# A change to a kernel

A Trainium2 kernel in raw Bass. Each change is traced through the code before it is run; then its result is given, and at the end why.

## The inputs

From the reference program:

~~~python
D_MODEL = 1024
BATCH = 1
SEQ = 256
DEPTH = 2
N_MIXERS = 2
N_A_LAYERS = (DEPTH + 1) // 2
N_B_LAYERS = DEPTH // 2
GLA_HEADS = 4
GLA_DK = (D_MODEL // 2) // GLA_HEADS
GLA_DV = D_MODEL // GLA_HEADS
GLA_GATE_RANK = 16
GLA_GATE_NORM = 16.0
GLA_CHUNK = 64
GLA_QK = GLA_HEADS * GLA_DK
GLA_V = GLA_HEADS * GLA_DV
GLA_IN = 2 * GLA_QK + 2 * GLA_V + 2 * GLA_GATE_RANK
DIFF_HEADS = 8
DIFF_DH = D_MODEL // DIFF_HEADS // 2
DIFF_QK = DIFF_HEADS * 2 * DIFF_DH
DIFF_V = DIFF_HEADS * 2 * DIFF_DH
DIFF_IN = 2 * DIFF_QK + DIFF_V
Q_BLOCK = 128
REL_BUCKETS = 32
REL_MAX_DIST = 128
D_FF = 2816
EPS = 1e-6
DEPTH_2 = 4
N_MIXERS_2 = 3
N_POOL_LAYERS = (DEPTH_2 + 2) // 3
N_GDN_LAYERS = (DEPTH_2 + 1) // 3
N_MLA_LAYERS = DEPTH_2 // 3
POOL_WIDTH = 2 * D_MODEL
POOL_WINDOWS = (2, 4, 8, 16)
POOL_GROUP = POOL_WIDTH // len(POOL_WINDOWS)
GDN_HEADS = 8
GDN_DK = 128
GDN_DV = 256
GDN_CONV = 4
GDN_CHUNK = 64
GDN_QK = GDN_HEADS * GDN_DK
GDN_V = GDN_HEADS * GDN_DV
MLA_HEADS = 16
def setup_inputs(seed=0):
    out = dict(first_inputs(seed))
    for name, value in second_inputs(seed + 1).items():
        if name != "x":
            out[name + "_2"] = value
    return out
def setup_inputs(seed=0):
    import zlib
    import numpy as np
    out = dict(_drawn_inputs(seed))
    spreads = {}
    factors = {'gla_o_norm_g': 3.422,
     'diff_qk_norm_g': 3.425,
     'diff_subln_g': 5.339,
     'norm_g_2': 2.902,
     'pool_scale_2': 5.687,
     'gdn_norm_g_2': 7.823,
     'mla_q_norm_g_2': 8.0,
     'mla_kv_norm_g_2': 8.0,
     'final_g_2': 2.797}
    for name, (base, spread) in spreads.items():
        noise = np.random.default_rng([zlib.crc32(name.encode()), seed]).standard_normal(out[name].shape)
        drawn = base * np.exp(spread * noise) if base else spread * noise
        out[name] = __import__('jax').numpy.asarray(drawn.astype(out[name].dtype))
    for name, factor in factors.items():
        out[name] = (out[name] * factor).astype(out[name].dtype)
    return out
~~~

## The kernel

This version passes the check below. Parts that the changes do not touch are left out, as marked.

~~~python
from contextlib import ExitStack, contextmanager
import numpy as np
import concourse.bass as bass
from concourse import mybir
F32 = mybir.dt.float32
F32R = mybir.dt.float32r
U32 = mybir.dt.uint32
I32 = mybir.dt.int32
ALU = mybir.AluOpType
ACT = mybir.ActivationFunctionType
AX_X = mybir.AxisListType.X
P = 128
SEQ = 256
TT = SEQ // P
DM = 1024
KD = DM // P
DFF = 2816
KF = DFF // P
BANK = 512
EPS = 1e-6
SLOTS = 4
SLOT = 1024
GLA_H, GLA_DK, GLA_DV, GLA_RANK = 4, 128, 256, 16
GLA_QK, GLA_V = GLA_H * GLA_DK, GLA_H * GLA_DV
GLA_NORM = 16.0
# ... lines 26 to 29 left out
DIFF_H, DIFF_DH = 8, 64
DIFF_AHEAD = 4
REL_BUCKETS, REL_MAX_DIST = 32, 128
# ... lines 33 to 36 left out
GDN_H, GDN_DK, GDN_DV, GDN_CONV = 8, 128, 256, 4
GDN_QK, GDN_V = GDN_H * GDN_DK, GDN_H * GDN_DV
MLA_H, MLA_NOPE, MLA_ROPE, MLA_DV = 16, 128, 64, 128
# ... lines 40 to 45 left out
def shape_constants():
# ... lines 47 to 52 left out
    for n in range(LEVELS):
        s = 1 << n
        block, second = p // (2 * s), (p // s) % 2
# ... lines 56 to 59 left out
    after = (p[:, None] > p[None, :]).astype(np.float32)
# ... lines 61 to 73 left out
    half = MLA_ROPE // 2
# ... lines 75 to 77 left out
    both = pairs.sum(axis=2)
    near = np.concatenate([both[:P // 2, :, :P // 2], both[P // 2:, :, P // 2:]], axis=0)[:, :LEVELS - 1]
    parts = dict(ident=np.eye(P, dtype=np.float32), pool=heads, gla=near.reshape(P, -1), gdn=gdn, diff=hot, mla=mla)
# ... lines 81 to 84 left out
    return np.ascontiguousarray(np.concatenate(list(parts.values()), axis=1), dtype=np.float32), at
ROWS = dict(norm=0, norm2=48, scale=80, bgate=112, gla_o=120, gdn_o=122, subln=124, qk=125, conv=128, mla_q=256, mla_kv=262)
GAINS = 266
VECS = 12
HEAD = 3
ARENA = 20480
class Count:
    def __init__(self, sem, n=0):
        self.sem, self.n, self.more = sem, n, 0
    def up(self, ins, k=1):
        ins.then_inc(self.sem, k)
        self.n += k
    def wait(self, eng, back=0):
        eng.wait_ge(self.sem, self.n + self.more - back)
    def take(self, eng, k=1):
        self.n += k
        self.wait(eng)
@contextmanager
def rounds(eng, times, counts):
    start = {c: c.n for c in counts}
    with eng.Fori(0, times) as i:
        for c, per in counts.items():
            c.more = i * per
        yield i
        for c, per in counts.items():
            assert c.n - start[c] == per, (c.sem, c.n - start[c], per)
            c.n, c.more = start[c] + times * per, 0
class At:
    def __init__(self, value, like):
        self.value, self.like = value, like
def number(i):
    return i.value if isinstance(i, At) else i
def like(i):
# ... lines 118 to 124 stand in the diff
        self.n = len(self.chunks)
        self.end = [max(p for p in range(self.n) if self.chunks[p][0] == n) + 1 for n in range(len(parts))]
    def pieces(self, i, p):
        n, k, nk, w = self.chunks[p]
        return self.parts[n][3](number(i), k, nk)
    def chunk(self, i, p):
        return self.chunk0 + number(i) * self.n + p
    def half(self, n):
        return (n, 0) if self.times > 1 else (0, n)
    def odd(self, i, part=0):
        return (self.block0 + like(i) * len(self.parts) + part) % 2
    def evacuated(self, i, part=0):
        return 2 + self.evac0 + number(i) * len(self.parts) + part + 1
class Plan:
    def __init__(self, gemms):
        self.order, self.chunk_at, self.loads, self.block_at = gemms, [], [], []
        block, loads = 0, [0] * SLOTS
        evac = {"dve_evac": 0, "act_evac": 0}
        before = None
        pooled = 0
        for g in gemms:
# ... lines 146 to 156 left out
            before = g
        self.named = {g.name: g for g in gemms}
    def slot(self, g, i, p):
        return (g.chunk0 + like(i) * g.n + p) % SLOTS
# ... lines 161 to 165 left out
def linear(name, w, kt, cols, times, per, first=0, evac="dve_evac"):
    def source(i, k, nk):
        ap = w[k * P:(k + nk) * P, bass.ds(i * cols + first, cols)].rearrange("(t k) n -> k t n", k=P)
        return [(lambda s: s[:, 0:nk * cols].rearrange("p (t n) -> p t n", t=nk), ap)]
    return Gemm(name, times, [(kt, cols, per, source)], evac)
# ... lines 171 to 177 left out
def gate_up(name, w):
    half = BANK // 2
    pair = w.rearrange("k (two f) -> k two f", two=2)
    def source(i, k, nk):
        view = lambda s, n: s.rearrange("p (t h f) -> p t h f", t=2, h=2)[:, 0:nk, n, :]
        return [(lambda s, n=n: view(s, n), pair[k * P:(k + nk) * P, n, bass.ds(i * half, half)].rearrange("(t k) f -> k t f", k=P))
                for n in range(2)]
# ... lines 185 to 192 stand in the diff
    return [linear(f"{st}.u", t["pool_w_in_2"][n], KD, BANK, blocks, 2),
            linear(f"{st}.gate", t["pool_w_in_2"][n], KD, BANK, blocks, 2, first=POOL_W, evac="act_evac"),
            *[linear(f"{st}.grp{g}", t["pool_w_grp_2"][n, g], POOL_W // len(POOL_WINDOWS) // P, BANK, 1, 2)
              for g in range(len(POOL_WINDOWS))],
            linear(f"{st}.out", t["pool_w_out_2"][n], POOL_W // P, BANK, TT, 2)]
# ... lines 198 to 231 left out
def build(nc, t, out, stages):
    konst, at = t["consts"], shape_constants()[1]
    ctx = ExitStack()
    with ctx:
        def sb(name, cols, dt=F32, parts=P):
            return ctx.enter_context(nc.sbuf_tensor(name, [parts, cols], dt))
        def sem(name):
            return ctx.enter_context(nc.semaphore(name))
# ... lines 240 to 246 stand in the diff
        ident = sb("ident", P)
        gains = sb("gains", GAINS)
        stage_const = sb("stage_const", 2048)
        stat = sb("stat", 96)
        rstd = sb("rstd", TT)
        eps = sb("eps", 1)
        one = sb("one", 1)
        warm = sb("warm", 1)
        arena = sb("arena", ARENA)
        def tiles(sizes, first=0, limit=ARENA - TT * DM):
            made = {}
            for name, cols in sizes.items():
                made[name] = arena[:, first:first + cols]
                first += cols
            assert first <= limit, first
            return made
        acc = ctx.enter_context(nc.psum_tensor("acc", [P, 4 * BANK], F32))
        tp = ctx.enter_context(nc.psum_tensor("tp", [P, 2 * BANK], F32))
        mx = ctx.enter_context(nc.psum_tensor("mx", [P, 2 * BANK], F32))
        raw_loaded = [sem(f"raw_loaded{s}") for s in range(SLOTS)]
# ... lines 267 to 270 left out
        S = Sems()
# ... lines 272 to 277 left out
        for st in stages:
            gemms += PRODUCTS[st.rstrip("0123")](t, st)
        plan = Plan(gemms)
        G = plan.named
        def slot(tile, g, i, p, off=0, n=SLOT):
            first = plan.slot(g, i, p) * SLOT + off
            return tile[:, first:first + n]
# ... lines 285 to 290 stand in the diff
            if g.pooled:
                eng.wait_ge(S["pool_split"], g.pool0 + g.chunk(i, p) - g.chunk0 + 1)
            else:
                eng.wait_ge(S["split"], SLOTS + g.chunk(i, p) - g.pool0 + 1)
        def wait_used(eng, g, i, p):
            eng.wait_ge(S["chunk_used"], SLOTS + g.chunk(i, p) + 1)
        def wait_block(eng, g, i, part=0):
            wait_used(eng, g, i, g.end[part] - 1)
        def wait_evacuated(eng, g, i, part=0, back=0):
            eng.wait_ge(S[g.evac], g.evacuated(i, part) - back)
        class Feed:
            def __init__(self, chunk):
                self.chunk, self.at = chunk, 0
            def to(self, c):
                for n in range(self.at, min(c, len(plan.chunk_at))):
                    self.chunk(*plan.chunk_at[n])
                self.at = max(self.at, min(c, len(plan.chunk_at)))
            def before_evac(self, g, i, part=0, ahead=HEAD):
                self.to(g.chunk(i, g.end[part]) + ahead)
# ... lines 310 to 319 left out
        for n, st in enumerate(("pool0", "gdn", "mla", "pool1")):
            norm_gain[st] = ROWS["norm2"] + n * KD
        first_product = {st: next(g for g in gemms if g.name.split(".")[0] == st) for st in stages}
        following = dict(zip(stages, stages[1:]))
        with_consts = [st for st in stages if not st.startswith("ffn")]
# ... lines 325 to 334 stand in the diff
        def pool_view(name, first=0, n=SEQ):
            return pool_t[name].rearrange("p (c t) -> p c t", c=4)[:, :, POOL_PAD + first:POOL_PAD + first + n]
        gla_t = tiles(dict(qk=2 * TT * BANK, row=SEQ, wide=TT * 2 * GLA_RANK, kq=2 * GLA_H * SEQ,
                           v=TT * GLA_V, silu=TT * GLA_V, z=2 * GLA_H * SEQ, la=2 * GLA_H * SEQ,
                           cum=2 * GLA_H * SEQ, st=TT * GLA_H * SEQ, near=TT * GLA_H * P // 2))
        gla_t["w2"], gla_t["lrt"] = gla_t["silu"][:, 0:2 * GLA_QK], gla_t["silu"][:, 2 * GLA_QK:2 * GLA_QK + SEQ]
        diff_t = tiles(dict(qk=2 * TT * BANK, bias=TT * DIFF_H * SEQ, qt=DIFF_H * SEQ, kz=2 * DIFF_H * SEQ, v=TT * DM,
# ... lines 342 to 363 left out
        last = 2 * qkv_blocks - 4
# ... lines 365 to 404 left out
        bias_stage = stages[stages.index("diff") - 1] if "diff" in stages else None
# ... lines 406 to 427 left out
        block = ctx.enter_context(nc.Block())
        @block.sync
        def _(sp):
            see = Seen()
            sp.dma_start(ident[:, :], konst[:, at["ident"][0]:at["ident"][0] + P]).then_inc(S["ident_loaded"], 16)
            def load_chunk(g, i, p):
                if isinstance(i, At):
                    wait_split(sp, g, At(i.value - SLOTS // g.n, i.like - SLOTS // g.n), p)
                elif g.chunk(i, p) >= SLOTS:
                    wait_split(sp, *plan.chunk_at[g.chunk(i, p) - SLOTS])
                for view, ap in g.pieces(i, p):
                    sp.dma_start(view(slot(w_raw, g, i, p)), ap).then_inc(raw_loaded[plan.slot(g, i, p)], 16)
# ... lines 440 to 468 left out
        def _(pool):
            see = Seen()
            def vec(row, count, ap, c0=0, cols=P):
# ... lines 472 to 491 left out
            def stage_free(st):
                g = first_product[st].before
                if g is not None:
                    wait_evacuated(pool, g, g.times - 1)
            def consts(st, name, free=None):
# ... lines 497 to 499 left out
                else:
                    wait_evacuated(pool, free, free.times - 1)
                pool.dma_start(stage_const[:, 0:cols], konst[:, c0:c0 + cols]).then_inc(S["const_loaded"], 16)
# ... lines 503 to 509 left out
            def diff():
# ... lines 511 to 513 left out
                for dst, src in small:
                    pool.dma_start(dst, src).then_inc(S["diff_small_loaded"], 16)
                see["diff_vec_ready"].take(pool)
                pool.dma_start(bias_vec, diff_t["vec"][0:DIFF_H, :]).then_inc(S["diff_vec_stored"], 16)
# ... lines 518 to 526 left out
            def gdn():
                consts("gdn", "gdn")
                for dst, src in (("a_log", "gdn_a_log_2"), ("dt", "gdn_dt_bias_2")):
                    pool.dma_start(gdn_t[dst], t[src].to_broadcast([P, GDN_H])).then_inc(S["gdn_small_loaded"], 16)
                pool.wait_ge(S["const_loaded"], const_count["gdn"])
# ... lines 532 to 548 left out
            def mla():
# ... lines 550 to 557 left out
                def rope(src, dst):
# ... lines 559 to 561 left out
                    pool.tensor_tensor(dst[:, :, :, 0:half], tmp[:, 0], tmp[:, 1], ALU.subtract).then_inc(S["pool_step"], 1)
# ... lines 563 to 591 left out
        def _(pe):
            see = Seen()
            pe.sem_inc(S["chunk_used"], SLOTS)
            pe.wait_ge(S["ident_loaded"], 16)
            for _ in range(4):
                pe.matmul(mx[:, BANK:BANK + P], ident[:, :], ident[:, :], start=True, stop=True)
            pe.wait_ge(S["norm_rows_loaded"], 16)
# ... lines 599 to 607 stand in the diff
                u = see["tp_ready"].n % 2
                for src, col in pairs:
                    last = pe.transpose(bank(tp, u, col, P), src, ident[:, :])
                see["tp_ready"].up(last)
                see["tp_free"].n += 1
# ... lines 613 to 617 left out
            def wait_bank(g, i, part):
                n = like(i) * len(g.parts) + part
                if n < 2 and not isinstance(i, At):
                    if g.block0 + n >= 2:
                        wait_evacuated(pe, *plan.block_at[g.block0 + n - 2])
                else:
                    wait_evacuated(pe, g, i, part, back=2)
            def product(g, i, xt, part=0, k0=0, need=None, between=None, only=None):
                if only is None or only == min(p for p in range(g.n) if g.chunks[p][0] == part):
                    wait_bank(g, i, part)
                kt, w = g.parts[part][0:2]
                for p, (n, k, nk, _) in enumerate(g.chunks):
                    if n != part or only not in (None, p):
                        continue
                    pe.wait_ge(S["rounded"], g.chunk(i, p) + 1)
                    x_of = {}
                    for kk in range(nk):
                        if need is not None and kk % 2 == 0:
                            need(k + kk)
                        hi, lo, tile = xt(k + kk) if callable(xt) else (*xt, k0 + k + kk)
                        b_hi = slot(w_hi, g, i, p, kk * w, w)
                        for t in (hi, lo):
                            for tok in range(TT):
                                x_of[kk, tok] = hi[:, tile * SEQ + tok * P:tile * SEQ + (tok + 1) * P]
                                pe.matmul(acc_of(g, i, part, tok, 0, w), t[:, tile * SEQ + tok * P:tile * SEQ + (tok + 1) * P], b_hi,
                                          start=t is hi and k + kk == 0, stop=False)
                    wait_split(pe, g, i, p)
                    for kk in range(nk):
                        for tok in range(TT):
                            last = pe.matmul(acc_of(g, i, part, tok, 0, w), x_of[kk, tok], slot(w_lo, g, i, p, kk * w, w),
                                             start=False, stop=k + kk == kt - 1)
                    last.then_inc(S["chunk_used"], 1)
                    if between is not None:
                        between(p)
            def product_t(g, i, need=None, between=None):
# ... lines 653 to 655 left out
                for p, (_, k, nk, _) in enumerate(g.chunks):
                    pe.wait_ge(S["rounded"], g.chunk(i, p) + 1)
# ... lines 658 to 669 left out
                    last.then_inc(S["chunk_used"], 1)
                    if between is not None:
                        between(p)
            def narrow(g, need=None):
                wait_bank(g, 0, 0)
                pe.wait_ge(S["rounded"], g.chunk(0, 0) + 1)
# ... lines 676 to 685 left out
                last.then_inc(S["chunk_used"], 1)
            def turn_narrow(g, src):
                wait_evacuated(pe, g, 0)
                w = g.parts[0][1]
                see["tp_free"].wait(pe, back=1)
# ... lines 691 to 704 left out
            def norm(st):
                late = (1, 2) if first_product[st].n > 1 else ()
                turn_x(st, [u for u in range(KD // 2) if (st, u) not in norm_units and u - 1 not in late])
                def need(k):
                    u = k // 2
                    if u in late:
                        turn_x(st, [u + 1])
                    turned(norm_units[st, u])
                return need
            def finish(g, xt, need=None, between=None, first=0):
                st = following.get(g.name.split(".")[0])
                for p in range(first, g.n):
                    product(g, 0, xt, need=need, between=between, only=p)
                product(g, 1, xt, between=lambda p: turn_x(st, (0, 1)) if p == 1 and st else None)
# ... lines 719 to 722 left out
                product(g, 0, xt, part=1, only=g.n - 2, need=need)
                if st:
                    turn_x(st, (0, 1))
                product(g, 0, xt, part=1, only=g.n - 1, need=need)
            def last_of(u0):
# ... lines 728 to 756 stand in the diff
                y = pool_t["y"]
                def row(p):
                    if p == 2:
                        see["pool_wide_ready"].take(pe)
                        for tok in range(TT):
# ... lines 762 to 780 left out
            def gla():
                need = norm("gla")
                lr_g, q_g, k_g, v0_g, g_g, v1_g, out_g = (G[f"gla.{n}"] for n in ("lr", "q", "k", "v0", "g", "v1", "out"))
                lrt, w2, qk, kq, v, st, wide = (gla_t[n] for n in ("lrt", "w2", "qk", "kq", "v", "st", "wide"))
                narrow(lr_g, need)
                def row():
# ... lines 787 to 791 left out
                def gates_of(j):
# ... lines 793 to 796 left out
                    if d == 1:
                        see["tp_free"].wait(pe, back=1)
# ... lines 799 to 814 left out
                def turn_qk(i, hp):
# ... lines 816 to 818 left out
                    if j < 2:
                        see["tp_free"].wait(pe, back=1)
# ... lines 821 to 911 left out
                u0 = see["tp_ready"].n
# ... lines 913 to 924 left out
            def diff():
# ... lines 926 to 996 left out
            def gdn():
# ... lines 998 to 1006 left out
                def after_conv(u):
# ... lines 1008 to 1010 left out
                    if u < 2 * qk_blocks:
                        kind, h0 = u // qk_blocks, u % qk_blocks * 2
# ... lines 1013 to 1157 left out
                u0 = see["tp_ready"].n
# ... lines 1159 to 1286 left out
        def _(act):
            see = Seen()
            act.sem_inc(S["act_evac"], 2)
            act.dma_start(rows[0:norm_rows, 0:P], t["norm_g"].rearrange("a b (k p) -> (a b k) p", p=P)).then_inc(S["norm_rows_loaded"], 16)
            step = see["act_step"]
            def round_chunk(g, i, p):
                n = g.chunks[p][2] * g.chunks[p][3]
                act.wait_ge(raw_loaded[plan.slot(g, i, p)], plan.loaded(g, i, p))
                act.wait_ge(S["chunk_used"], g.chunk(i, p) + 1)
                act.activation(slot(w_hi, g, i, p, 0, n), slot(w_raw, g, i, p, 0, n), ACT.Copy).then_inc(S["rounded"], 1)
            feed = Feed(round_chunk)
            def hi_part(dst, k, gain=None):
                see["tp_ready"].take(act)
                u = (see["tp_ready"].n - 1) % 2
                hi = dst[0]
                if gain is None:
                    last = act.activation(hi[:, bass.ds(k * SEQ, BANK)], bank(tp, u), ACT.Copy)
                else:
                    for c in range(2):
                        last = act.activation(hi[:, (k + c) * SEQ:(k + c + 1) * SEQ], bank(tp, u, c * SEQ, SEQ), ACT.Copy,
                                              scale=gains[:, gain(k + c):gain(k + c) + 1])
                see["turned_hi"].up(last)
# ... lines 1309 to 1323 left out
            def norm(st):
                if first_product[st].before is None:
                    see["gains_ready"].take(act)
                    for u in range(KD // 2):
                        norm_part(st, [u])
                        feed.to(u + 1)
                    squares(st)
                    return
                g = first_product[st]
                if st not in begun:
                    norm_part(st, (0, 1))
                if g.n == 1:
                    act.activation(warm[:, :], eps[:, :], ACT.Sqrt)
                    norm_part(st, (2, 3))
                    feed.to(g.chunk0 + SLOTS)
                    squares(st)
                    return
                feed.to(g.chunk0 + SLOTS)
                squares(st)
                norm_part(st, (2,))
                feed.to(g.chunk0 + SLOTS + 1)
                norm_part(st, (3,))
            def finish(g):
                feed.before_evac(g, 0)
                st = following.get(g.name.split(".")[0])
                if st:
                    feed.to(g.chunk(1, 0) + SLOTS + 1)
                    norm_part(st, (0, 1))
                    begun.add(st)
                if g is gemms[-1]:
                    feed.to(g.chunk(1, 0) + SLOTS + 1)
                    wait_evacuated(act, g, 0)
                    half_squares(0)
                    act.activation(warm[:, :], eps[:, :], ACT.Sqrt)
                feed.before_evac(g, 1)
# ... lines 1359 to 1370 left out
            def last_norm():
# ... lines 1372 to 1378 left out
                see["stat_ready"].up(last)
                see["rstd_ready"].take(act)
                for tok in range(TT):
                    see["out_ready0"].up(act.activation(last_t["out"][:, tok * DM:tok * DM + BANK], last_t["xg"][:, tok * BANK:(tok + 1) * BANK],
                                                        ACT.Copy, scale=rstd[:, tok:tok + 1]))
# ... lines 1384 to 1416 stand in the diff
            def scaled_evac(g, i, dst, width, func, first=0):
                wait_block(act, g, i)
                w = g.parts[0][1]
                for tok in range(TT):
# ... lines 1421 to 1452 left out
            def gla():
# ... lines 1454 to 1502 left out
                down, up = -1.0 / GLA_NORM, 1.0 / GLA_NORM
# ... lines 1504 to 1528 left out
                def quadrants(n):
                    s_n = 1 << n
                    for tok in range(TT):
                        act.wait_ge(S["gla_s_ready"], TT * (n + 1) + tok + 1)
                        for b in range(P // (2 * s_n)):
                            for a in range(2):
                                rows, into = 2 * s_n * b + s_n * a, 2 * s_n * b + s_n * (1 - a)
# ... lines 1536 to 1622 left out
            def diff():
# ... lines 1624 to 1693 left out
            def gdn():
# ... lines 1695 to 1744 left out
                def silu(u):
                    cols = slice(u % 2 * BANK, (u % 2 + 1) * BANK)
                    act.wait_ge(S["tp_free"], 2 + tapped[u])
                    see["gdn_conv_done"].up(act.activation(conv[:, cols], conv[:, cols], ACT.Silu))
# ... lines 1749 to 1818 left out
                for i in range(1, blocks):
# ... lines 1820 to 1823 left out
                    if i < blocks - 1:
                        def between():
                            feed.before_evac(qkv_g, i, ahead=SLOTS)
                            if i == blocks - 2:
                                evac_late(i)
# ... lines 1829 to 1950 left out
        def _(dve):
# ... lines 1952 to 1954 left out
            dve.sem_inc(S["tp_free"], 2)
            step = see["dve_step"]
            dve.memset(eps[:, :], EPS).then_inc(S["init_done"], 1)
            dve.memset(one[:, :], 1.0).then_inc(S["init_done"], 1)
            see["rows_turned"].take(dve)
            see["gains_ready"].up(dve.tensor_copy(gains[:, 0:norm_rows], mx[:, 0:norm_rows]))
            see["gains_ready"].wait(dve)
            def low_chunk(g, i, p):
# ... lines 1963 to 1965 left out
                dve.wait_ge(S["rounded"], g.chunk(i, p) + 1)
                dve.tensor_tensor(slot(w_lo, g, i, p, 0, n), slot(w_raw, g, i, p, 0, n),
                                  slot(w_hi, g, i, p, 0, n).bitcast(F32), ALU.subtract).then_inc(S["split"], 1)
# ... lines 1969 to 1971 left out
            def lo_part(dst, k, gain=None):
                see["turned_hi"].take(dve)
                see["tp_ready"].n += 1
                u = unit()
                hi, lo = dst
                if gain is None:
                    last = dve.tensor_tensor(lo[:, bass.ds(k * SEQ, BANK)], bank(tp, u), hi[:, bass.ds(k * SEQ, BANK)].bitcast(F32),
                                             ALU.subtract)
                else:
                    for c in range(2):
                        cols = slice((k + c) * SEQ, (k + c + 1) * SEQ)
                        last = dve.scalar_tensor_tensor(out=lo[:, cols], in0=bank(tp, u, c * SEQ, SEQ),
                                                        scalar=gains[:, gain(k + c):gain(k + c) + 1],
                                                        in1=hi[:, cols].bitcast(F32), op0=ALU.mult, op1=ALU.subtract)
                see["tp_free"].up(last)
            def plain_part(dst):
                see["tp_ready"].take(dve)
                see["tp_free"].up(dve.tensor_copy(dst, bank(tp, unit())))
# ... lines 1990 to 1996 left out
            def norm(st):
                if first_product[st].before is None:
                    for u in range(KD // 2):
                        norm_part(st, [u])
                        feed.to(u + 1)
                    rms()
                    return
                g = first_product[st]
                if st not in begun:
                    norm_part(st, (0, 1))
                if g.n == 1:
                    norm_part(st, (2, 3))
                    feed.to(g.chunk0 + SLOTS)
                else:
                    feed.to(g.chunk0 + SLOTS)
                    norm_part(st, (2,))
                    feed.to(g.chunk0 + SLOTS + 1)
                    norm_part(st, (3,))
                rms()
# ... lines 2016 to 2048 left out
            def narrow_evac(g, dst):
                wait_block(dve, g, 0)
                w = g.parts[0][1]
                dve.tensor_copy(dst[0:w, :], acc_of(g, 0, 0, 0, 0, SEQ)[0:w, :]).then_inc(S["dve_evac"], 1)
            def take_narrow(g, dst):
                see["tp_ready"].take(dve)
                w = g.parts[0][1]
                for tok in range(TT):
                    last = dve.tensor_scalar(dst[:, tok * w:(tok + 1) * w], bank(tp, unit(), tok * w, w), rstd[:, tok:tok + 1], None, ALU.mult)
                    if tok == 0:
                        step.up(last)
                see["tp_free"].up(last)
                see["tp_free"].wait(dve)
# ... lines 2062 to 2095 stand in the diff
                norm(st)
                see["rstd_ready"].wait(dve)
                for tok in range(TT):
                    last = dve.tensor_scalar(pool_t["wide"][:, tok * P:(tok + 1) * P], one[:, 0:1].to_broadcast([P, P]),
                                             rstd[:, tok:tok + 1], None, ALU.mult)
# ... lines 2101 to 2103 left out
                def evac_t(i):
                    wait_block(dve, u_g, i)
                    row = pool_t["row"].rearrange("p (a t) -> p a t", a=1).to_broadcast([P, 2, SEQ])
# ... lines 2107 to 2129 left out
                for i in range(u_g.times):
                    feed.before_evac(u_g, i)
                    if i == 0:
                        dve.wait_ge(S["const_loaded"], const_count[st])
# ... lines 2134 to 2146 left out
                for n in range(len(POOL_WINDOWS)):
# ... lines 2148 to 2150 left out
                    if n == 0:
                        wait_evacuated(dve, gate, gate.times - 1)
# ... lines 2153 to 2160 left out
            def gla():
                lr_g, q_g, k_g, v0_g, g_g, v1_g, out_g = (G[f"gla.{n}"] for n in ("lr", "q", "k", "v0", "g", "v1", "out"))
                z, la, cum, kq, wide = (gla_t[n] for n in ("z", "la", "cum", "kq", "wide"))
# ... lines 2164 to 2172 left out
                dve.tensor_tensor(gla_t["lrt"][0:2 * GLA_RANK, :], acc_of(lr_g, 0, 0, 0, 0, SEQ)[0:2 * GLA_RANK, :],
                                  gla_t["row"][0:2 * GLA_RANK, :], ALU.mult).then_inc(S["dve_evac"], 1)
# ... lines 2175 to 2195 left out
                def sums(d):
                    see["gla_log_ready"].wait(dve, back=1 - d)
# ... lines 2198 to 2252 left out
                dve.sem_inc(S["tp_free"], 4)
# ... lines 2254 to 2310 left out
            def diff():
# ... lines 2312 to 2322 left out
                for m in range(2):
                    rows = slice(m * DIFF_DH, (m + 1) * DIFF_DH)
# ... lines 2325 to 2420 left out
            def gdn():
# ... lines 2422 to 2445 left out
                def convolve(u):
                    see["turned_hi"].take(dve)
                    see["tp_ready"].n += 1
                    for k in range(GDN_CONV - 2, -1, -1):
                        back = GDN_CONV - 1 - k
# ... lines 2451 to 2479 left out
                    dve.sem_inc(S["tp_free"], 1)
# ... lines 2481 to 2516 left out
                            see["tp_free"].up(dve.tensor_copy(gdn_square(part(name, q), 0, 1), src))
# ... lines 2518 to 2545 left out
                    see["tp_free"].up(dve.tensor_tensor(heads(gdn_t["k0"][:, half * BANK:(half + 1) * BANK]), heads(bank(tp, unit())), r,
                                                        ALU.mult))
# ... lines 2548 to 2613 left out
                def gated(h):
                    if h % 2 == 0:
                        wait_evacuated(dve, gate_g, h // 2)
                    for tok, o in enumerate((values(0, h), o1[:, h * GDN_DV:(h + 1) * GDN_DV])):
                        n = tok * GDN_H + h
                        c0 = tok * BANK + h % 2 * GDN_DV
                        silu = gdn_early_gate(h // 2)[:, c0:c0 + GDN_DV] if h < 4 else gates(tok, h)
# ... lines 2621 to 2637 left out
            def mla():
# ... lines 2639 to 2684 left out
                for i in range(gate_g.times):
# ... lines 2686 to 2689 left out
                    if i == 2:
                        see["tp_ready"].take(dve)
                        for h in range(2):
                            rows = slice(h * MLA_ROPE, (h + 1) * MLA_ROPE)
# ... lines 2694 to 2702 left out
                    see["tp_free"].up(dve.tensor_copy(mla_t["qr"], bank(tp, unit(), 0, SEQ)))
# ... lines 2704 to 2707 left out
                        see["tp_free"].up(dve.tensor_copy(mla_t["pt"][:, h * 3 * P:(h + 1) * 3 * P], bank(tp, unit(), 0, 3 * P)))
# ... lines 2709 to 2777 left out
~~~

## The check

Each version is built for the chip and then run in the instruction-level simulator with its race detector on. The run must end, and the outputs must be finite and agree with the reference within bounds. A version can fail by a data race, a semaphore race, a deadlock, NaN or inf, wrong values, a read of memory that it has not written, or a refusal by the build. The simulator fills memory that was never written with NaN and refuses most reads of bytes that still belong to an earlier tile.

## Change 1, to the kernel above

~~~diff
--- before.py
+++ after.py
@@ -118,7 +118,7 @@
     return i.like if isinstance(i, At) else i
 class Gemm:
     def __init__(self, name, times, parts, evac="dve_evac", turn_by=None):
-        self.name, self.times, self.parts, self.evac = name, times, parts, evac
+        self.name, self.times, self.parts, self.evac, self.in_mx = name, times, parts, evac, False
         self.chunks = [(n, k, min(per, kt - k), w) for n, (kt, w, per, _) in enumerate(parts) for k in range(0, kt, per)]
         if turn_by is not None:
             self.chunks.sort(key=lambda c: (c[1] // turn_by, c[0], c[1]))
@@ -185,8 +185,9 @@
     return Gemm(name, DFF // half, [(KD, BANK, 2, source)])
 def ffn_products(t, st):
     n = int(st[-1])
-    return [gate_up(f"{st}.up", t["ffn_w_gu"][n // 2, n % 2]),
-            linear(f"{st}.down", t["ffn_w_down"][n // 2, n % 2], KF, BANK, TT, 2)]
+    down = linear(f"{st}.down", t["ffn_w_down"][n // 2, n % 2], KF, BANK, TT, 2)
+    down.in_mx = True
+    return [gate_up(f"{st}.up", t["ffn_w_gu"][n // 2, n % 2]), down]
 def pool_products(t, st):
     n = int(st[-1])
     blocks = POOL_W // BANK
@@ -240,7 +241,8 @@
         w_raw = sb("w_raw", SLOTS * SLOT)
         w_hi = sb("w_hi", SLOTS * SLOT, F32R)
         w_lo = sb("w_lo", SLOTS * SLOT, F32R)
-        norm_hi, norm_lo = sb("norm_hi", KD * SEQ, F32R), sb("norm_lo", KD * SEQ, F32R)
+        norm_both = sb("norm_both", 2 * KD * SEQ, F32R)
+        norm_hi, norm_lo = norm_both[:, 0:KD * SEQ], norm_both[:, KD * SEQ:2 * KD * SEQ]
         inner_hi, inner_lo = sb("inner_hi", KF * SEQ, F32R), sb("inner_lo", KF * SEQ, F32R)
         norm_t, inner_t = (norm_hi, norm_lo), (inner_hi, inner_lo)
         x = sb("x", TT * DM)
@@ -285,6 +287,8 @@
         def bank(base, index, off=0, n=BANK):
             return base[:, index * BANK + off:index * BANK + off + n]
         def acc_of(g, i, part, tok, off=0, n=BANK):
+            if g.in_mx and number(i) == 0:
+                return bank(mx, tok, off, n)
             b = (g.odd(i, part) * 2 + tok) * BANK + off
             return acc[:, b:b + n]
         def wait_split(eng, g, i, p):
@@ -325,10 +329,16 @@
         const_count = {st: 16 * (n + 1) for n, st in enumerate(with_consts)}
         UP = DFF // (BANK // 2)
         LOOPED = (UP - 3) // 2 * 2
+        assert LOOPED + 2 < UP
         junk = arena[:, ARENA - TT * DM:]
         rows = arena[:, ARENA - TT * DM - 3 * P:ARENA - TT * DM]
         norm_rows = ROWS["norm2"]
-        ffn_t = tiles(dict(silu=2 * BANK, act=2 * BANK))
+        ffn_t = tiles(dict(gate=BANK, act=2 * BANK, wide=TT * P, row=SEQ))
+        def ffn_pair(i, kind):
+            tile = acc[:, kind * 2 * BANK:(kind + 1) * 2 * BANK] if like(i) % 2 == 0 else (mx, tp)[kind][:, :]
+            return tile.rearrange("p (c a t) -> p a c t", c=2, a=2)
+        def ffn_act(i):
+            return ffn_t["act"][:, like(i) % 2 * BANK:(like(i) % 2 + 1) * BANK]
         pool_t = tiles(dict(u=POOL_T, even=POOL_T, odd=POOL_T, p=4 * SEQ, wide=TT * P, row=SEQ, y=TT * POOL_W))
         pool_first = sum(a.shape[1] for a in pool_t.values())
         last_t = tiles(dict(g=DM, xg=TT * BANK, out=TT * DM), first=pool_first)
@@ -599,9 +609,8 @@
             see["rows_turned"].up(pe.transpose(mx[:, 0:norm_rows], rows[0:norm_rows, 0:P], ident[0:norm_rows, 0:norm_rows]))
             def turn_rows():
                 pe.wait_ge(S["vec_loaded"], 16 * VECS)
-                pe.wait_ge(S["gains_ready"], 1)
                 for n, count in enumerate((P, P, GAINS - 2 * P)):
-                    last = pe.transpose(mx[:, n * P:n * P + count], rows[0:count, n * P:(n + 1) * P], ident[0:count, 0:count])
+                    last = pe.transpose(bank(mx, 1, n * P, count), rows[0:count, n * P:(n + 1) * P], ident[0:count, 0:count])
                 see["rows_turned"].up(last)
             def turn(pairs):
                 see["tp_free"].wait(pe, back=1)
@@ -728,29 +737,63 @@
                 return lambda k: turned(u0 + k // 2)
             def ffn(st):
                 up, down = G[f"{st}.up"], G[f"{st}.down"]
-                need = norm(st)
-                act = ffn_t["act"]
-                u0 = see["tp_ready"].n
-                def turn_act(i):
-                    wait_evacuated(pe, up, i)
-                    half = up.odd(i) * BANK
-                    turn([(act[:, half + tok * SEQ + c * P:half + tok * SEQ + (c + 1) * P], c * SEQ + tok * P) for c in range(2) for tok in range(TT)])
-                product(up, 0, norm_t, need=need)
+                need_x = norm(st)
+                lo_before = see["ffn_lo_ready"].n
+                see["ffn_lo_ready"].n += UP
+                def block(i, need=None, between=None):
+                    tile = lambda c: ffn_pair(i, c // 2)[:, :, c % 2, :]
+                    for p, (_, k, nk, _) in enumerate(up.chunks):
+                        pe.wait_ge(S["rounded"], up.chunk(i, p) + 1)
+                        for kk in range(nk):
+                            if need is not None and kk % 2 == 0:
+                                need(k + kk)
+                            both = norm_both[:, :].rearrange("p (a n) -> p a n", a=2)[:, :, (k + kk) * SEQ:(k + kk + 1) * SEQ]
+                            for c in range(BANK // P):
+                                pe.matmul(tile(c), slot(w_hi, up, i, p, kk * BANK + c * P, P), both, start=k + kk == 0, stop=False,
+                                          skip_group_check=True)
+                        wait_split(pe, up, i, p)
+                        for kk in range(nk):
+                            for c in range(BANK // P):
+                                last = pe.matmul(tile(c)[:, 0, :], slot(w_lo, up, i, p, kk * BANK + c * P, P),
+                                                 norm_hi[:, (k + kk) * SEQ:(k + kk + 1) * SEQ], start=False, stop=k + kk == KD - 1,
+                                                 skip_group_check=True)
+                        last.then_inc(S["chunk_used"], 1)
+                        if between is not None:
+                            between(p)
+                def rows_under(p):
+                    if p == 2:
+                        see["ffn_wide_ready"].take(pe)
+                        for tok in range(TT):
+                            last = pe.matmul(bank(mx, 0, tok * P, P), ffn_t["wide"][:, tok * P:(tok + 1) * P], ident[:, :], start=True, stop=True)
+                        see["ffn_row_sum"].up(last)
+                        if st == bias_stage:
+                            pe.wait_ge(S["const_loaded"], const_count["diff"])
+                            pe.wait_ge(S["diff_small_loaded"], 32)
+                            see["diff_vec_sum"].up(pe.matmul(bank(mx, 1)[0:DIFF_H, :], diff_t["table"][0:REL_BUCKETS, :],
+                                                             stage_const[0:REL_BUCKETS, 0:2 * SEQ], start=True, stop=True))
+                    if p == 2 and first_product[st].before is None:
+                        turn_rows()
+                for n in (1, 2):
+                    if up.block0 >= n:
+                        wait_evacuated(pe, *plan.block_at[up.block0 - n])
+                block(0, need_x, rows_under)
+                see["ffn_row_ready"].take(pe)
                 if first_product[st].before is None:
-                    turn_rows()
+                    pe.wait_ge(S["gains_ready"], 2)
                 if st == bias_stage:
-                    pe.wait_ge(S["const_loaded"], const_count["diff"])
-                    pe.wait_ge(S["diff_small_loaded"], 32)
-                    see["diff_vec_sum"].up(pe.matmul(mx[0:DIFF_H, 0:2 * SEQ], diff_t["table"][0:REL_BUCKETS, :],
-                                                     stage_const[0:REL_BUCKETS, 0:2 * SEQ], start=True, stop=True))
-                with rounds(pe, LOOPED // 2, {see["tp_ready"]: 2, see["tp_free"]: 2}) as r:
+                    pe.wait_ge(S["diff_vec_ready"], 1)
+                block(1)
+                with rounds(pe, LOOPED // 2, {}) as r:
                     for n in range(2):
-                        product(up, At(2 * r + n + 1, n + 1), norm_t)
-                        turn_act(At(2 * r + n, n))
-                for i in range(LOOPED + 1, UP):
-                    product(up, i, norm_t)
-                    turn_act(i - 1)
-                finish(down, inner_t, need=last_of(u0), between=lambda p: turn_act(UP - 1) if p == 0 else None)
+                        i = At(2 * r + n + 2, n + 2)
+                        wait_evacuated(pe, up, i, back=2)
+                        block(i)
+                for i in range(LOOPED + 2, UP):
+                    wait_evacuated(pe, up, i, back=2)
+                    block(i)
+                def need_act(k):
+                    pe.wait_ge(S["ffn_lo_ready"], lo_before + k // 2 + 1)
+                finish(down, inner_t, need=need_act)
             def pool_mixer(st):
                 need = norm(st)
                 u_g, gate = G[f"{st}.u"], G[f"{st}.gate"]
@@ -1384,33 +1427,45 @@
             def ffn(st):
                 up, down = G[f"{st}.up"], G[f"{st}.down"]
                 norm(st)
-                silu = ffn_t["silu"]
-                def gate(i):
+                def copy_half(i):
                     wait_block(act, up, i)
-                    wait_evacuated(act, up, i, back=2)
-                    half = up.odd(i) * BANK
-                    for tok in range(TT):
-                        last = act.activation(silu[:, half + tok * SEQ:half + (tok + 1) * SEQ], acc_of(up, i, 0, tok, 0, SEQ), ACT.Silu,
-                                              scale=rstd[:, tok:tok + 1])
-                    see["sg_ready"].up(last)
-                feed.before_evac(up, 0)
+                    act.activation(ffn_t["gate"].rearrange("p (c t) -> p c t", c=2), ffn_pair(i, 0)[:, 1], ACT.Copy)
+                    see["ffn_half_ready"].up(act.activation(ffn_act(i).rearrange("p (c t) -> p c t", c=2), ffn_pair(i, 1)[:, 1], ACT.Copy))
+                def silu(i):
+                    see["ffn_gate_ready"].take(act)
+                    see["ffn_silu_ready"].up(act.activation(ffn_t["gate"], ffn_t["gate"], ACT.Silu))
+                def hi_act(i):
+                    see["ffn_act_ready"].take(act)
+                    see["ffn_hi_ready"].up(act.activation(inner_hi[:, bass.ds(2 * number(i) * SEQ, BANK)], ffn_act(i), ACT.Copy))
                 see["rstd_ready"].take(act)
-                gate(0)
+                feed.to(up.chunk(0, 2) + SLOTS)
+                see["ffn_row_sum"].take(act)
+                see["ffn_row_ready"].up(act.activation(ffn_t["row"], bank(mx, 0, 0, SEQ), ACT.Copy))
                 if st == bias_stage:
                     see["diff_vec_sum"].take(act)
-                    see["diff_vec_ready"].up(act.activation(diff_t["vec"][0:DIFF_H, :], mx[0:DIFF_H, 0:2 * SEQ], ACT.Copy))
-                with rounds(act, LOOPED // 2, {see["tp_ready"]: 2, see["turned_hi"]: 2, see["sg_ready"]: 2}) as r:
+                    see["diff_vec_ready"].up(act.activation(diff_t["vec"][0:DIFF_H, :], bank(mx, 1)[0:DIFF_H, :], ACT.Copy))
+                feed.before_evac(up, 0)
+                copy_half(0)
+                silu(0)
+                feed.before_evac(up, 1)
+                hi_act(0)
+                copy_half(1)
+                silu(1)
+                counts = ("ffn_half_ready", "ffn_gate_ready", "ffn_silu_ready", "ffn_act_ready", "ffn_hi_ready")
+                with rounds(act, LOOPED // 2, {see[c]: 2 for c in counts}) as r:
                     for n in range(2):
-                        i = At(2 * r + n + 1, n + 1)
+                        i = At(2 * r + n + 2, n + 2)
                         feed.looped(up, i)
-                        gate(i)
-                        hi_part(inner_t, 2 * (2 * r + n))
+                        hi_act(At(2 * r + n + 1, n + 1))
+                        copy_half(i)
+                        silu(i)
                 feed.skip(up, LOOPED)
-                for i in range(LOOPED + 1, UP):
+                for i in range(LOOPED + 2, UP):
                     feed.before_evac(up, i)
-                    gate(i)
-                    hi_part(inner_t, 2 * (i - 1))
-                hi_part(inner_t, 2 * (UP - 1))
+                    hi_act(i - 1)
+                    copy_half(i)
+                    silu(i)
+                hi_act(UP - 1)
                 if first_product[st].before is None:
                     see["gains_ready"].take(act)
                 finish(down)
@@ -2062,34 +2117,54 @@
             def ffn(st):
                 up, down = G[f"{st}.up"], G[f"{st}.down"]
                 norm(st)
-                silu, act_t = ffn_t["silu"], ffn_t["act"]
+                gate = ffn_t["gate"].rearrange("p (c t) -> p c t", c=2)
+                row = ffn_t["row"].rearrange("p (c t) -> p c t", c=1).to_broadcast([P, 2, SEQ])
                 def times_up(i):
-                    see["sg_ready"].take(dve)
-                    half = up.odd(i) * BANK
-                    for tok in range(TT):
-                        at_tok = slice(half + tok * SEQ, half + (tok + 1) * SEQ)
-                        last = dve.scalar_tensor_tensor(out=act_t[:, at_tok], in0=acc_of(up, i, 0, tok, SEQ, SEQ),
-                                                        scalar=rstd[:, tok:tok + 1], in1=silu[:, at_tok], op0=ALU.mult, op1=ALU.mult)
+                    see["ffn_half_ready"].take(dve)
+                    act_i = ffn_act(i).rearrange("p (c t) -> p c t", c=2)
+                    step.up(dve.tensor_tensor(gate, ffn_pair(i, 0)[:, 0], gate, ALU.add))
+                    last = dve.tensor_tensor(act_i, ffn_pair(i, 1)[:, 0], act_i, ALU.add)
                     last.then_inc(S["dve_evac"], 1)
-                feed.before_evac(up, 0)
+                    step.wait(dve)
+                    see["ffn_gate_ready"].up(dve.tensor_tensor(gate, gate, row, ALU.mult))
+                    wait_evacuated(dve, up, i)
+                    step.up(dve.tensor_tensor(act_i, act_i, row, ALU.mult))
+                    see["ffn_silu_ready"].take(dve)
+                    step.wait(dve)
+                    see["ffn_act_ready"].up(dve.tensor_tensor(ffn_act(i), ffn_t["gate"], ffn_act(i), ALU.mult))
+                def lo_act(i):
+                    see["ffn_hi_ready"].take(dve)
+                    at_i = bass.ds(2 * number(i) * SEQ, BANK)
+                    see["ffn_lo_ready"].up(dve.tensor_tensor(inner_lo[:, at_i], ffn_act(i), inner_hi[:, at_i].bitcast(F32), ALU.subtract))
                 see["rstd_ready"].wait(dve)
-                times_up(0)
+                for tok in range(TT):
+                    last = dve.tensor_scalar(ffn_t["wide"][:, tok * P:(tok + 1) * P], one[:, 0:1].to_broadcast([P, P]),
+                                             rstd[:, tok:tok + 1], None, ALU.mult)
+                see["ffn_wide_ready"].up(last)
+                feed.to(up.chunk(0, 2) + SLOTS)
                 if first_product[st].before is None:
                     see["rows_turned"].take(dve)
-                    see["gains_ready"].up(dve.tensor_copy(gains[:, norm_rows:GAINS], mx[:, norm_rows:GAINS]))
+                    see["gains_ready"].up(dve.tensor_copy(gains[:, norm_rows:GAINS], bank(mx, 1, norm_rows, GAINS - norm_rows)))
                     see["gains_ready"].wait(dve)
-                with rounds(dve, LOOPED // 2, {see["tp_free"]: 2, see["tp_ready"]: 2, see["turned_hi"]: 2, see["sg_ready"]: 2}) as r:
+                feed.before_evac(up, 0)
+                see["ffn_row_ready"].take(dve)
+                times_up(0)
+                feed.before_evac(up, 1)
+                lo_act(0)
+                times_up(1)
+                counts = ("dve_step", "ffn_half_ready", "ffn_gate_ready", "ffn_silu_ready", "ffn_act_ready", "ffn_hi_ready", "ffn_lo_ready")
+                with rounds(dve, LOOPED // 2, {see[c]: 4 if c == "dve_step" else 2 for c in counts}) as r:
                     for n in range(2):
-                        i = At(2 * r + n + 1, n + 1)
+                        i = At(2 * r + n + 2, n + 2)
                         feed.looped(up, i)
+                        lo_act(At(2 * r + n + 1, n + 1))
                         times_up(i)
-                        lo_part(inner_t, 2 * (2 * r + n))
                 feed.skip(up, LOOPED)
-                for i in range(LOOPED + 1, UP):
+                for i in range(LOOPED + 2, UP):
                     feed.before_evac(up, i)
+                    lo_act(i - 1)
                     times_up(i)
-                    lo_part(inner_t, 2 * (i - 1))
-                lo_part(inner_t, 2 * (UP - 1))
+                lo_act(UP - 1)
                 residual(down, 0.5)
             def pool_mixer(st):
                 u_g, gate = G[f"{st}.u"], G[f"{st}.gate"]
~~~

### Trace

1. Hunks in order.
 - `Gemm` gains `in_mx`. `ffn_products` sets it on `down`.
 - `norm_both` replaces the separate `norm_hi` and `norm_lo` with the same bytes, 2*8*256 columns.
 - `acc_of` sends block 0 of `down` to mx banks 0 and 1.
 - `ffn_t` becomes gate 512, act 1024, wide 256, row 256. `ffn_pair` gives even blocks acc banks 0-3 and odd blocks mx+tp.
 - `turn_rows` moves to mx bank 1 and drops its `gains_ready` wait.
 - PE `ffn` computes transposed blocks directly. ACT and DVE get a new handshake (`ffn_half/gate/silu/act/hi/lo_ready`, `ffn_wide_ready`, `ffn_row_sum`, `ffn_row_ready`). The tp transposes of the activation disappear.

2. Spaces. `ffn_t` sums to 2048 columns, as silu 1024 + act 1024 did, so what lies beyond column 2048 keeps its neighbour. `norm_both` adds nothing.

3. Shapes of a block. `tile(c)` is `[P, a=2, t=256]` with strides 256 and 1, exactly bank c%2 of the pair. The moving operand `both` is `[P, 2, 256]`, 512 columns, hi then lo. Each bank sees one `start` (k+kk==0). The `w_lo` product then adds onto `[:, 0, :]`, where the start matmul set the bits. Half 0 holds w_hi·x_hi + w_lo·x_hi and half 1 holds w_hi·x_lo, the same three terms as `product`. The slot columns are gate 0-255 and up 256-511, so c=0,1 is gate and c=2,3 is up.

4. Half 1 never receives a `stop`. Could the builder object? Every matmul of the block carries `skip_group_check=True`. Its handling is not shown. On the chip the Trainium skill's PSUM page says `last_mm` has no observable effect, so the data is right.

5. Block counts. UP=11 and LOOPED=8. Blocks 0 and 1 are peeled, the loop runs i=2..9, and 10 is the tail. The new assert is 10<11. In the loop PE waits for `evacuated(i) - 2`, which is block i-2, the last holder of the same banks. Block 2 waits for block 0, 9 for 7, and 10 for 8.

6. Who else holds those banks at entry? Block 0 takes all of acc; the `for n in (1, 2)` waits cover the two preceding blocks. Block 1 takes tp, whose last x transposes were read by `hi_part` and `lo_part`. Block 0 reads `norm_lo` for all k behind `need_x`, and `lo_part` reads tp before writing it. The body of `turned` is left out, but the old product read the same low parts behind the same `need`. Block 1 takes mx after `ffn_row_ready`, then `gains_ready` 2 in the first stage or `diff_vec_ready` 1 in the bias stage. Within block 0 those are all the mx readers.

7. The removed `gains_ready` ≥ 1 wait: can the row sum overwrite mx bank 0 before DVE copies the norm gains? PE first takes `ffn_wide_ready`, which DVE raises long after `see["gains_ready"].wait(dve)`. The second copy reads bank 1, columns 48..265, all written by `turn_rows` (128+128+10).

8. Leaving the stage. `down` block 0 (mx) waits through `wait_bank` for `block_at[block0-2]`, up block 9, which used mx and tp. That also frees tp for the later `turn_x`. `down` block 1 (acc) waits for up block 10. A following mixer's first block waits for `down` 0 and its second for `down` 1. The other acc pair was cleared by up 10. A mixer touching mx after its first product is therefore ordered behind the mx evacuation.

9. Deadlock at entry. Both feeds go to `chunk(0,2)+4`, so the last chunk fed is chunk0+5, needing chunk0+1 used. PE uses that before `rows_under(2)`. DVE raises `ffn_wide_ready` before that feed. ACT takes `ffn_row_sum` after chunk0+2 is used; chunk0+3 is already fed, so block 0 ends. `before_evac(up, 0)` reaches chunk0+6, needing chunk0+2. `before_evac(up, 1)` reaches chunk0+10, needing chunk0+6 of block 1. No cycle.

10. The bias stage now waits for `const_loaded` and `diff_small_loaded` within block 0 instead of after it. Would Pool wait for something block 0 must finish? The first lines of Pool's `diff` and part of `consts` are left out, so this stays open without evidence of a cycle.

11. Feed over the loop. After `before_evac(up, 1)` the position is +11. Eight looped blocks of four chunks make +43, and `before_evac(up, 10)` goes to +47. Block 9's head reaches +42, in up block 10, so no loop trip reaches `down`. `looped` and `skip` are left out; `skip(up, LOOPED)` receives a number of blocks, which fits a relative advance.

12. The single `gate` tile. `copy_half(i)` overwrites it after `hi_act(i-1)` took `ffn_act_ready`, raised by DVE's last read of gate. `ffn_act(i)` reuses the half of i-2: its DVE reader `lo_act(i-2)` precedes `times_up(i-1)` on DVE, whose `ffn_act_ready` ACT has taken. For i=2: lo_act(0), times_up(1), hi_act(1), copy_half(2).

13. DVE read-after-write. The gate add is covered by `step.wait`, the act add by `wait_evacuated(dve, up, i)`, and the row product on act by the second `step.wait`. Silu is awaited through its semaphore. Two steps per block give 4 `dve_step` per round, and the other counts are 2, as declared. ACT's five counts are also 2. PE's rounds have no counts.

14. PSUM sharing between ACT and DVE. ACT copies half 1 of all four banks, then signals, and DVE reads half 0 of the same banks only after `ffn_half_ready`. ACT's next PSUM read is in the other set. Each DVE add has one PSUM input.

15. Values. `wide` against ident gives out[m, n] = rstd[n], a row over tokens. Gate and up are both multiplied by it, silu follows on gate, then the product. Output columns `2*i*SEQ` match k-tiles 2i and 2i+1. `need_act(k)` waits for `lo_before + k//2 + 1`; k=20 needs all 11.

16. `wide` is written earlier than silu once was, at columns 1536-1791. DVE reaches it after the previous stage's final evacuation and the norm, so earlier arena readers feeding that product are done. The tp counters lose 11 on every engine alike; `unit()` and `see["tp_ready"].n % 2` follow them. A hard-coded parity in left-out lines cannot be checked.

17. Weighing. No printed line yields a fault. The riskiest new access is block 1 writing mx and tp, closed by `need_x`, `see["ffn_row_ready"].take(pe)` and the `gains_ready` and `diff_vec_ready` waits. Remaining doubt lies in the group check on half 1, Pool's unseen waits before the bias loads, and the unseen feed helpers. The forecast is a pass.

Verdict before the run: it passes the check (chance of passing: 77 in 100).

### Result

The version passed the check. It also gave the right result on a Trainium2 chip.

## Why change 1 passed

A near version deadlocked:

~~~text
DeadlockException: Deadlock detected!
simulate(): machine quiescent with 24 timeline(s) still parked — deadlock:
  core 0 I-11810: parked on SemWait { wait: SyncWait { sync_type: semaphore, id: 141, ant_name: Some("tp_ready"), wait_mode: sem_ge_imm, wait_value: Some(4), wait_reg: None }, receive_overhead_ns: 8 }
  core 0 I-1343: parked on SemWait { wait: SyncWait { sync_type: semaphore, id: 117, ant_name: Some("dve_evac"), wait_mode: sem_ge_imm, wait_value: Some(15), wait_reg: None }, receive_overhead_ns: 8 }
[cut]
~~~

From that version to this one:

~~~diff
--- before.py
+++ after.py
@@ -762,5 +762,5 @@
                             between(p)
                 def rows_under(p):
-                    if p == 1:
+                    if p == 2:
                         see["ffn_wide_ready"].take(pe)
                         for tok in range(TT):
~~~

The place most easily broken is PE's new `see["ffn_wide_ready"].take(pe)` inside block 0. DVE raises that count only after its whole `norm(st)`, whose last turned part is unit 3. PE turns that unit itself, late: `late = (1, 2)` leaves units 2 and 3 to `need`. `need(2)` in chunk 1 calls `turn_x(st, [2])`, and `need(4)` in chunk 2 calls `turn_x(st, [3])`. `between(p)` runs after chunk p, so `if p == 2` puts the take behind the turn of unit 3.

With `if p == 1` PE waits for `ffn_wide_ready` with only units 0 to 2 turned. The norm then waits for a fourth turn: I-11810 is parked on `tp_ready` at 4, likely ACT's `hi_part` in the first stage. DVE needs that part's `turned_hi`, so it never writes `wide`. The other wait, `dve_evac` at 15, is likely Pool waiting for the first ffn to end: 2 + 11 + 1 + 1 = 15 for `down` block 1.

The rule comes from the code: a queue must not wait for a result that depends on an instruction standing later on the same queue. The message agrees with it.

The trace in hindsight. The forecast was right. Step 9 came nearest to deciding it, but tested only the weight chunks: "DVE raises `ffn_wide_ready` before that feed" never asks which turns DVE's `norm` needs first. Those are four, and the fourth is issued in chunk 2, so the decisive reason is missing. Its chunk numbers recount: +5 needs +1, +6 needs +2, +10 needs +6.

Steps 10 and 11 rested on left-out lines (Pool's start, `looped`, `skip`), as did part of step 6 (`turned`). The pass settles step 10's cycle and the builder's view of half 1 in step 4. The correct chip result supports the arithmetic of steps 3 and 15.

To carry over. When a wait is placed between the chunks of a product that also issues its own input turns on demand, list every turn that the awaited result needs and check that each is issued before the wait on that queue.
